# A change to a kernel

A Trainium2 kernel in raw Bass. Each change is traced through the code before it is run; then its result is given, and at the end why.

## The inputs

From the reference program:

~~~python
D_MODEL = 1024
BATCH = 1
SEQ = 512
DEPTH = 2
DEC_BATCH = 1
DEC_SEQ = 32
PAST_LEN = 512
CHUNK = 64
Q_BLOCK = 128
HEAD_DIM = 64
H_A = 8
H_B = 8
IDX_HEADS = 8
IDX_DIM = 64
IDX_TOPK_MAX = 256
H_C = 8
DK_C = 128
DV_C = 128
CONV_W = 4
D_FF = 4 * D_MODEL
REL_BUCKETS = 32
REL_MAX_DIST = 256
FFN_RES = 0.5
EPS = 1e-6
D_A = H_A * HEAD_DIM
D_B = H_B * HEAD_DIM
AB_SIZES = (D_A, D_A, D_A, IDX_HEADS * IDX_DIM, IDX_DIM, IDX_HEADS, D_B, D_B, D_B, H_B)
AB_IN = sum(AB_SIZES)
C_QKV = 2 * H_C * DK_C + H_C * DV_C
C_SIZES = (C_QKV, H_C * DV_C, H_C, H_C)
C_IN = sum(C_SIZES)
kernel_name = 'hybrid_dsa_fox_gdn_stream_step'
_drawn_inputs = setup_inputs
def setup_inputs(seed: int = 0) -> dict:
    key = jax.random.key(seed)
    ks = jax.random.split(key, 32)
    def nrm(k, shape, s):
        return s * jax.random.normal(k, shape, jnp.float32)
    dt = jnp.exp(jax.random.uniform(ks[20], (H_C,), jnp.float32, math.log(1e-3), math.log(1e-1)))
    return {
        'x_prompt': nrm(ks[0], (BATCH, SEQ, D_MODEL), 1.0),
        'x_sample': nrm(ks[1], (DEC_BATCH, DEC_SEQ, D_MODEL), 1.0),
        'cache_a_k': nrm(ks[2], (DEC_BATCH, PAST_LEN, H_A, HEAD_DIM), 1.0),
        'cache_a_v': nrm(ks[3], (DEC_BATCH, PAST_LEN, H_A, HEAD_DIM), 1.0),
        'cache_a_idx_k': nrm(ks[4], (DEC_BATCH, PAST_LEN, IDX_DIM), 1.0),
        'cache_b_k': nrm(ks[5], (DEC_BATCH, PAST_LEN, H_B, HEAD_DIM), 1.0),
        'cache_b_v': nrm(ks[6], (DEC_BATCH, PAST_LEN, H_B, HEAD_DIM), 1.0),
        'cache_b_logf': jax.nn.log_sigmoid(2.0 + nrm(ks[7], (DEC_BATCH, PAST_LEN, H_B), 1.0)),
        'state_c_conv': nrm(ks[8], (DEC_BATCH, CONV_W - 1, C_QKV), 1.0),
        'state_c_rec': nrm(ks[9], (DEC_BATCH, H_C, DK_C, DV_C), 0.2),
        'c_prompt': nrm(ks[10], (BATCH, D_MODEL), 1.0),
        'c_sample': nrm(ks[11], (DEC_BATCH, D_MODEL), 1.0),
        'rel_bias': nrm(ks[12], (REL_BUCKETS, H_A), 0.5),
        'ab_w_in': nrm(ks[13], (D_MODEL, AB_IN), D_MODEL ** -0.5),
        'ab_b_f': 2.0 + nrm(ks[14], (H_B,), 0.1),
        'ab_w_out': nrm(ks[15], (D_A + D_B, D_MODEL), (D_A + D_B) ** -0.5),
        'gdn_w_in': nrm(ks[16], (D_MODEL, C_IN), D_MODEL ** -0.5),
        'gdn_conv_w': nrm(ks[17], (CONV_W, C_QKV), CONV_W ** -0.5),
        'gdn_A_log': jnp.log(jax.random.uniform(ks[18], (H_C,), jnp.float32, 1.0, 16.0)),
        'gdn_dt_bias': dt + jnp.log(-jnp.expm1(-dt)),
        'gdn_norm_w': 1.0 + nrm(ks[19], (DV_C,), 0.1),
        'gdn_w_out': nrm(ks[21], (H_C * DV_C, D_MODEL), (H_C * DV_C) ** -0.5),
        'norm_pre': 1.0 + nrm(ks[22], (DEPTH, 3, D_MODEL), 0.1),
        'norm_post': 1.0 + nrm(ks[23], (DEPTH, 3, D_MODEL), 0.1),
        'ada_w': nrm(ks[24], (DEPTH, D_MODEL, 9 * D_MODEL), 0.5 * D_MODEL ** -0.5),
        'ada_b': nrm(ks[25], (DEPTH, 9 * D_MODEL), 0.01),
        'ffn_w_gate': nrm(ks[26], (DEPTH, 2, D_MODEL, D_FF), D_MODEL ** -0.5),
        'ffn_w_up': nrm(ks[27], (DEPTH, 2, D_MODEL, D_FF), D_MODEL ** -0.5),
        'ffn_w_down': nrm(ks[28], (DEPTH, 2, D_FF, D_MODEL), D_FF ** -0.5),
    }
def setup_inputs(seed=0):
    import zlib
    import numpy as np
    out = dict(_drawn_inputs(seed))
    spreads = {}
    factors = {'cache_b_logf': 2.707}
    for name, (base, spread) in spreads.items():
        noise = np.random.default_rng([zlib.crc32(name.encode()), seed]).standard_normal(out[name].shape)
        drawn = base * np.exp(spread * noise) if base else spread * noise
        out[name] = jnp.asarray(drawn.astype(out[name].dtype))
    for name, factor in factors.items():
        out[name] = (out[name] * factor).astype(out[name].dtype)
    return out
~~~

## The kernel

This version passes the check below. Parts that the changes do not touch are left out, as marked.

~~~python
from contextlib import ExitStack
import numpy as np
import concourse.bass as bass
from concourse import mybir
F32 = mybir.dt.float32
F32R = mybir.dt.float32r
ALU = mybir.AluOpType
ACT = mybir.ActivationFunctionType
AX = mybir.AxisListType
P = 128
D = 1024
TP, TS = 512, 32
T = TP + TS
HT = T // 2
KD = D // P
DFF = 4 * D
KB = DFF // D
LAYERS, SUBS = 2, 3
# ... lines 19 to 27 left out
FFN_PAIRS = KB * (KD + KD // 2)
# ... lines 29 to 32 left out
UNITS = 2 * PAIRS
SLOTS = 4
# ... lines 35 to 46 stand in the diff
                    ("ffn2", FFN_PAIRS), ("gdn_in", GDN_PAIRS), ("gdn_out", OUT_PAIRS), ("ffn3", FFN_PAIRS)):
        out[name] = at
        at += n
    assert at == PAIRS and PAIRS % 2 == 0
    return out
FIRST = first_pairs()
Z_IK, Z_W, Z_IQ, Z_KA, Z_QA, Z_VA, Z_KB, Z_QB, Z_VB = 0, 1, 2, 6, 10, 14, 18, 22, 26
# ... lines 54 to 58 left out
ARENA = 25600
# ... lines 60 to 63 left out
CHUNKS = TP // CHUNK
# ... lines 65 to 68 left out
class Cutter:
    def __init__(self, flat, at=0):
        self.flat, self.at = flat, at
    def __call__(self, dims, **sizes):
        n = int(np.prod(list(sizes.values())))
        got = self.flat[:, self.at:self.at + n]
        self.at += n
        assert self.at <= self.flat.shape[1], self.at
        return got.rearrange(f"p ({dims}) -> p {dims}", **sizes) if len(sizes) > 1 else got
def build(nc, io):
    with ExitStack() as ctx:
        def sb(name, shape, dt=F32):
            return ctx.enter_context(nc.sbuf_tensor(name, shape, dt))
        def sem(name):
            return ctx.enter_context(nc.semaphore(name))
# ... lines 84 to 94 left out
        mod = sb("mod", [P, ADA_TILES, 2])
        c_t = sb("c_t", [P, KD, 2])
        ada_b = sb("ada_b", [P, ADA_TILES])
        g_pre = sb("g_pre", [P, LAYERS * SUBS * KD])
        g_post = sb("g_post", [P, LAYERS * SUBS * KD])
        scale_in = sb("scale_in", [P, LAYERS * SUBS, KD, 2])
        gate_out = sb("gate_out", [P, LAYERS * SUBS, KD, 2])
        spare = nc.alloc_sbuf_tensor_at("spare", [P, 2 * KD * T], F32, offset=hid_at)
        spare_h = nc.alloc_sbuf_tensor_at("spare_h", [P, 2 * KD * T], F32, offset=h_at)
        rel_sb = sb("rel_sb", [32, NH])
        diag_mask = sb("diag_mask", [P, P])
        tail_mask = sb("tail_mask", [P, TS])
        sel = sb("sel", [P, NH])
        b_f = sb("b_f", [P, 1])
        norm_col = sb("norm_col", [P, 1])
# ... lines 110 to 114 left out
        ones = sb("ones", [P, P])
        ident = sb("ident", [P, P])
        one_col = sb("one_col", [P, 1])
        eps_col = sb("eps_col", [P, 1])
        arena = sb("arena", [P, ARENA])
        cut = Cutter(arena)
        y = cut("k t", k=KD, t=T)
        sq = cut("k t", k=2, t=T)
        tmp = cut("k t", k=2, t=T)
        h32 = cut("k t", k=2, t=T)
# ... lines 125 to 132 stand in the diff
        scores[0] = cut("n", n=P)
        p_turned = cut("r b q", r=2, b=5, q=P)
# ... lines 135 to 138 left out
        fb = Cutter(arena, Z_VA * T)("m", m=REL)
        onehot = Cutter(arena, Z_VB * T)("m", m=REL)
        cut = Cutter(arena, Z_IQ * T)
        neg_logits = cut("r t", r=2, t=T)
        probs = cut("r t", r=2, t=T)
        cut = Cutter(spare[:])
# ... lines 145 to 149 left out
        bias_s = relu
        fox_qs = cut("r q", r=2, q=P)
# ... lines 152 to 160 stand in the diff
        conv_at = cut.at
        g_mask = cut("k n", k=4 + LEVELS, n=P)
# ... lines 163 to 172 left out
        ends = cut("c", c=CHUNKS + 1)
# ... lines 174 to 179 left out
        cut = Cutter(arena, conv_at)
# ... lines 181 to 183 left out
        cut = Cutter(spare[:])
# ... lines 185 to 190 left out
        cut = Cutter(spare[:])
        w_neg = cut("h t", h=NH, t=T)
        qk_t = cut("h t", h=NH, t=TP)
        cut = Cutter(spare_h[:])
        low, low_m, inv, inv_t, t2, k_beta, v_beta = (cut("u n", u=2, n=TP) for _ in range(7))
        cut = Cutter(spare_h[:])
        state_q = cut("h e", h=NH, e=P)
        v_new = cut("c h n", c=2, h=NH, n=P)
        cut = Cutter(spare[:])
        g_sq, g_out = cut("r t", r=2, t=T), cut("r t", r=2, t=T)
        g_rstd = cut("h t", h=NH, t=T)
        psum = ctx.enter_context(nc.psum_tensor("psum", [P, 8, 512], F32))
        def halves(bank):
            return psum[:, bank:bank + 2, 0:HT]
        def split(ap):
            return ap.rearrange("p (b t) -> p b t", b=2)
        in_loaded = sem("in_loaded")
        out_stored = sem("out_stored")
        w_loaded = [sem(f"w_loaded{s}") for s in range(SLOTS)]
        w_rounded = sem("w_rounded")
# ... lines 211 to 221 stand in the diff
        ada_added = sem("ada_added")
        c_ready = sem("c_ready")
        consts = sem("consts")
        cond_ready = sem("cond_ready")
# ... lines 226 to 268 left out
        state_stored = sem("state_stored")
# ... lines 270 to 320 left out
        g_rstd_ready = sem("g_rstd_ready")
        g_own = sem("g_own")
# ... lines 323 to 329 stand in the diff
                for h in range(NH if i != "s" else 2):
                    items.append((mixer, i, h))
# ... lines 332 to 334 left out
        for e, (mixer, i, h) in enumerate(items):
# ... lines 336 to 366 left out
        steps = ["s"] + list(range(CHUNKS))
# ... lines 368 to 377 left out
        def scores_after(m):
# ... lines 379 to 394 stand in the diff
                for s in range(SLOTS):
                    sp.wait_ge(unit_done, SLOTS * i + s - SLOTS + 1)
                    sp.dma_start(raw[:, s], io["w_stream"][SLOTS * i + s]).then_inc(w_loaded[s], 16)
            sp.wait_ge(x_ready, KD * LAYERS * SUBS)
            sp.dma_start(io["y_t"].rearrange("(k p) t -> p k t", p=P), x[:]).then_inc(out_stored, 16)
            sp.wait_ge(out_stored, 16)
            sp.wait_ge(state_stored, 16 * 9)
            sp.wait_ge(logf_stored, 16)
# ... lines 403 to 409 left out
        def _(pe):
            def ada_product():
# ... lines 412 to 436 stand in the diff
                pe.wait_ge(bank_free[u], n + 1)
                for k in range(KD):
                    if ready:
                        ready(k)
# ... lines 441 to 480 left out
            def ffn(f, n0, n_pre):
# ... lines 482 to 484 left out
                def downs(kb, first):
                    def ready(k):
                        pe.wait_ge(hid_ready, KD * (KB * f + kb) + k + 1)
# ... lines 488 to 495 stand in the diff
                with pe.Fori(1, KD // 2) as j:
# ... lines 497 to 499 left out
                with pe.Fori(1, KB) as kb:
                    first = n0 + kb * (FFN_PAIRS // KB)
                    with pe.Fori(0, KD // 2) as j:
                        gate_up(first + 2 * j, n0 % 2)
                        gate_up(first + 2 * j + 1, (n0 + 1) % 2)
                    downs(kb, first)
# ... lines 506 to 513 stand in the diff
            norm_sum(2)
            def product(first, pairs, hi, lo, ready=None):
                if ready:
                    first_pair(first, hi, lo, ready)
                n, end = first + bool(ready), first + pairs
# ... lines 519 to 522 left out
                            unit(1, n + 2 * i + at, (n + at) % 2, hi, lo)
                if (end - n) % 2:
# ... lines 525 to 530 stand in the diff
                                   start=True, stop=True)
                mm.then_inc(rel_made, 1)
            def turn_weights(first):
                pe.wait_ge(bank_free[0], first + 2 + 2)
                pe.wait_ge(bank_free[1], first + 2 + 2)
# ... lines 536 to 747 left out
            def gdn_turn(q, at, free, done):
# ... lines 749 to 751 left out
                mm.then_inc(done, 1)
            def gdn_level(q, l):
                u, b = q % 2, 4 * (q % 2)
                tiles = [slice(t * P, (t + 1) * P) for t in range(tiles_of(q))]
# ... lines 756 to 766 left out
            def gdn_level_ends(q, l):
                u, b = q % 2, 4 * (q % 2)
                tiles = [slice(t * P, (t + 1) * P) for t in range(tiles_of(q))]
# ... lines 770 to 789 left out
            def recur_v(n, g):
# ... lines 791 to 793 left out
                for j in range(QUAD):
                    h = QUAD * g + j
                    if c == "s":
                        m, r, t, to = TS, TS * j, slice(TP, T), psum[TS * j:TS * (j + 1), g, 0:P]
                    else:
                        m, r, t = CHUNK, CHUNK * (c % 2), slice(CHUNK * c, CHUNK * (c + 1))
                        to = psum[r:r + m, g, j * P:(j + 1) * P]
# ... lines 801 to 803 left out
            def recur_kv(n, g):
                c = steps[n]
                pe.wait_ge(v_new_ready, 2 * n + g + 1)
                for j in range(QUAD):
                    h = QUAD * g + j
                    if c == "s":
                        r = slice(TS * j, TS * (j + 1))
                        kd, v, at, to = kdec_s[r, g, :], v_new_s[r, g, :], (TS * j, 0), psum[:, 4 + j, g * P:(g + 1) * P]
                    else:
                        kd, v, at = gz[:, GZ_K + h, c // 2 * P:(c // 2 + 1) * P], v_new[:, c % 2, h, :], (0, 0)
                        to = psum[:, 4 + g, j * P:(j + 1) * P]
                    mm = pe.matmul(to, kd, v, start=True, stop=True, tile_position=at)
                mm.then_inc(kv_made, 1)
            def recur_o(n, g):
# ... lines 818 to 821 left out
                for j in range(QUAD):
# ... lines 823 to 829 left out
                    to = psum[:, out_bank(n, g), j * m:(j + 1) * m]
# ... lines 831 to 833 left out
            def gated_norm_sums():
                pe.wait_ge(state_new, 2 * len(steps))
# ... lines 836 to 887 left out
        def _(act):
            def round_weight(c, kb=0):
# ... lines 890 to 892 left out
                act.wait_ge(w_loaded[s], 16 * (kb * (BLOCK_UNITS // SLOTS) + c // SLOTS + 1))
                act.activation(w_hi[:, s], raw[:, s], ACT.Copy).then_inc(w_rounded, 1)
            def round_behind(first):
                return lambda k: round_weight(first + k + AHEAD)
            def squares(n, src, ready=None, then=None):
                for k in range(KD):
                    if ready:
                        ready(k)
                    if KD * n + k >= 2:
                        act.wait_ge(sq_summed, KD * n + k - 1)
                    if k == KD - 1 and (n % 2 or n == 0):
                        act.preload_act_table_set(LN_EXP)
                    act.activation(sq[:, k % 2], src[:, k], ACT.Square).then_inc(sq_ready, 1)
                    if then and k:
                        then(k - 1)
                if then:
                    then(KD - 1)
# ... lines 910 to 914 left out
            def y_squares(n, ready, behind):
# ... lines 916 to 918 left out
                act.wait_ge(cond_ready, 2 * (n // 2) + 2)
# ... lines 920 to 924 left out
            def rsqrt_mean(n):
# ... lines 926 to 929 left out
                act.activation(split(lnv), halves(4), ACT.Ln, bias=eps_col[:], scale=1.0 / D).then_inc(ln_done, 1)
                act.wait_ge(ln_done, n + 1)
                act.activation(rstd, lnv, ACT.Exp, scale=-0.5).then_inc(rstd_ready, 1)
            def modulate(n, sub):
                for k in range(KD):
# ... lines 935 to 937 left out
                    for to in (h32[:, k % 2], h_hi[:, k])[:2 - k % 2]:
                        for g, (a, b) in enumerate(GROUPS):
                            op = act.activation(to[:, a:b], tmp[:, k % 2, a:b], ACT.Identity,
# ... lines 941 to 957 stand in the diff
                        for u in range(2):
                            round_weight(2 * (n0 + j) + u + AHEAD, kb)
                    if not last:
                        for m in range(KD):
                            round_weight(2 * (n0 + KD) + m + AHEAD, kb)
                with act.Fori(0, KB - 1) as kb:
                    block_of(kb, False)
# ... lines 965 to 984 stand in the diff
            ffn(0, FIRST["ffn0"])
            y_squares(1, lambda k: y_evacuated(FIRST["ffn0"], k), rounds_last(FIRST["ffn0"]))
            rsqrt_mean(1)
            squares(2, x, lambda k: x_added(0, k))
# ... lines 989 to 994 left out
            def store(name, src):
                act.dma_start(io[name].rearrange("(k p) t -> p k t", p=P), src).then_inc(state_stored, 16)
            def spread_rel():
# ... lines 998 to 1002 left out
                act.dma_start(bass.AP(io["rel_spread"].tensor, 0, [[REL_AT, NH], [REL + 1, P], [1, REL]]),
                              fb[0:NH, :].unsqueeze(1).broadcast_to([NH, P, REL])).then_inc(rel_spread, 16)
# ... lines 1005 to 1019 left out
            def weights_out():
# ... lines 1021 to 1023 left out
                act.activation(wi_tok[0:TS, 4, :], psum[0:TS, 7, 0:NH], ACT.Copy, scale=NH ** -0.5).then_inc(wi_ready, 1)
# ... lines 1025 to 1072 left out
            def forget_logs():
# ... lines 1074 to 1076 left out
                steps = ((v, z[r, Z_W, :], ACT.Identity, dict(bias=b_f[r, :])), (a, v, ACT.Abs, {}),
                         (ex, a, ACT.Exp, dict(scale=-1.0)), (ln, ex, ACT.Ln, dict(bias=one_col[r, :])))
                for k, (to, of, func, how) in enumerate(steps):
                    act.activation(to, of, func, **how).then_inc(fox_own, 1)
                    act.wait_ge(fox_own, k + 1)
            n0 = FIRST["ab_in"]
            act.dma_start(onehot[0:32, :], io["onehot"]).then_inc(onehot_loaded, 16)
            act.dma_start(cache_ik, io["cache_ik"]).then_inc(cache_loaded["ik"], 16)
            load_cache("A")
            act.dma_start(fox_f[FOX_ROW:FOX_ROW + NH, TP:2 * TP], io["cache_logf"]).then_inc(fox_loaded, 16)
# ... lines 1087 to 1089 left out
            for m in range(6, Z_TILES):
# ... lines 1091 to 1102 left out
                if m == SCORE_UNITS + 4:
                    act.wait_ge(fox_copied, 1)
                    act.dma_start(io["b_logf"], fox_w[FOX_ROW:FOX_ROW + NH, 0, :]).then_inc(logf_stored, 16)
# ... lines 1106 to 1111 left out
            act.dma_start(io["a_ik"], z[0:HD, Z_IK, :]).then_inc(state_stored, 16)
# ... lines 1113 to 1122 left out
            def pre_norm(n, norm):
                squares(norm, x, lambda k: x_added(n - 1, k))
                rsqrt_mean(norm)
                modulate(n, n)
            def feed_forward(f, n, norm, name):
                pre_norm(n, norm)
# ... lines 1129 to 1137 stand in the diff
            pre_norm(4, 8)
            n0 = FIRST["gdn_in"]
            done = [0]
            def in_turn(ins):
                done[0] += 1
                ins.then_inc(row_own, 1)
                act.wait_ge(row_own, done[0])
            def one_plus_exp(v, to):
                in_turn(act.activation(to, v, ACT.Abs))
                in_turn(act.activation(to, to, ACT.Exp, scale=-1.0))
                act.activation(to, to, ACT.Ln, bias=one_col[:]).then_inc(rows_lin, 1)
# ... lines 1149 to 1156 left out
            def conv_store(m):
                act.wait_ge(conv_done, m + 1)
                act.activation(gz[:, m, 0:TP], conv_acc[:, m % 2], ACT.Silu).then_inc(conv_silu, 1)
# ... lines 1160 to 1164 left out
            def gate_out_silu(j):
                m = QKV + j
                act.wait_ge(unit_done, 2 * n0 + m + 3)
                act.activation(split(gz[:, GZ_G + j]), halves(2 * (m % 2)), ACT.Silu).then_inc(bank_free[m % 2], 1)
# ... lines 1169 to 1174 left out
            act.activation(split(row_b), halves(2), ACT.Copy).then_inc(bank_free[1], 1)
# ... lines 1176 to 1192 left out
            act.activation(gz[:, 0:QKV, TP:T], conv_sum, ACT.Silu).then_inc(sample_silu, 1)
# ... lines 1194 to 1198 left out
            act.dma_start(io["p_conv"].rearrange("(k p) j -> p k j", p=P), conv_last).then_inc(state_stored, 16)
            act.dma_start(io["s_conv"].rearrange("(k p) j -> p k j", p=P), conv_s[:, :, TS:]).then_inc(state_stored, 16)
            act.wait_ge(lens_summed, 2 * NH + 1)
            act.dma_start(g_mask, io["g_mask"]).then_inc(gdn_masks, 16)
            act.dma_start(state_s, io["state_rec"].rearrange("h d e -> d h e")).then_inc(gdn_state, 16)
            act.preload_act_table_set(LN_EXP)
            act.activation(row_lr[:, 0:TP], psum[:, 4, :], ACT.Ln, bias=eps_col[:])
            act.activation(row_lr[:, TP:T], psum[:, 5, 0:TS], ACT.Ln, bias=eps_col[:]).then_inc(lens_ln, 1)
# ... lines 1207 to 1210 left out
            act.activation(ends, ends, ACT.Exp).then_inc(rows_exp, 1)
# ... lines 1212 to 1214 left out
            act.activation(keys_s.rearrange("p (h n) -> p h n", n=TS), rows_c[:, TP:T].unsqueeze(1)
                           .broadcast_to([P, 4, TS]), ACT.Copy).then_inc(rows_exp, 1)
# ... lines 1217 to 1239 left out
            def gdn_copy(q, l):
                u, n, b = q % 2, size(q), 4 * (q % 2)
                act.wait_ge(t2_made, level_at(q, l) + 1)
                act.activation(t2[:, u, 0:n], psum[:, b + 3, 0:n], ACT.Copy).then_inc(t2_copied, 1)
            def gdn_solved(q):
                u, n, b = q % 2, size(q), 4 * (q % 2)
                act.wait_ge(wu_made, q + 1)
                if q < NH:
                    act.activation(w_neg[:, q, 0:TP], psum[:, b + 2, :], ACT.Copy, scale=-1.0)
                    act.activation(gz[:, GZ_V + q, 0:TP], psum[:, b + 3, :], ACT.Copy).then_inc(wu_out, 1)
                else:
                    act.activation(w_neg[:, sample_heads(q), TP:T], as_heads(psum[:, b + 2, 0:P]), ACT.Copy, scale=-1.0)
                    act.activation(u_s[:, q - NH, :], psum[:, b + 3, 0:P], ACT.Copy).then_inc(wu_out, 1)
            act.wait_ge(state_stored, 16 * 7)
# ... lines 1254 to 1267 left out
            for n, c in enumerate(steps):
                m, t = (TS, slice(TP, T)) if c == "s" else (CHUNK, slice(CHUNK * c, CHUNK * (c + 1)))
                for g in range(2):
                    act.wait_ge(o_made, 2 * n + g + 1)
                    act.activation(gz[:, GZ_Q + QUAD * g:GZ_Q + QUAD * (g + 1), t],
                                   psum[:, out_bank(n, g), 0:QUAD * m].rearrange("p (h t) -> p h t", t=m),
                                   ACT.Copy).then_inc(o_out, 1)
            act.wait_ge(o_out, 2 * len(steps))
# ... lines 1276 to 1287 left out
            act.wait_ge(state_new, 2 * len(steps))
            act.dma_start(io["p_rec"].rearrange("h d e -> d h e"), state_p).then_inc(state_stored, 16)
            act.dma_start(io["s_rec"].rearrange("h d e -> d h e"), state_s).then_inc(state_stored, 16)
# ... lines 1291 to 1295 left out
        def _(dve):
# ... lines 1297 to 1301 left out
            dve.memset(one_col[:], 1.0).then_inc(consts, 1)
            dve.memset(rstd, 0.0).then_inc(bank_free[0], 1)
# ... lines 1304 to 1345 stand in the diff
                    if k < KD:
                        if KD * n + k >= 2:
                            dve.wait_ge(h32_ready, KD * n + k - 1)
                        dve.tensor_tensor(tmp[:, k % 2], x[:, k], rstd, ALU.mult).then_inc(scaled, 1)
# ... lines 1350 to 1356 left out
            def y_squares(n, k):
# ... lines 1358 to 1360 left out
                else:
                    dve.wait_ge(sq_summed, KD * n + k)
                    dve.tensor_tensor(tmp[:, 0], tmp[:, 0], sq[:, k % 2], ALU.add).then_inc(sq_summed, 1)
            def ffn(f, n0, n_norm):
                def block_of(kb, begins, ends):
                    q = KD * (KB * f + kb)
                    for j in range(KD):
                        n = n0 + kb * (3 * KD // 2) + j
                        dve.wait_ge(unit_done, 2 * n + 2)
                        dve.wait_ge(bank_free[0], n + 2)
                        dve.tensor_tensor(split(h32[:, j % 2]), split(silu[:, j % 2]), halves(2), ALU.mult)\
                            .then_inc(bank_free[1], 1)
                        dve.wait_ge(bank_free[1], n + 2)
                        dve.tensor_copy(hid_hi[:, j], h32[:, j % 2]).then_inc(hid_rounded, 1)
# ... lines 1375 to 1382 stand in the diff
                        if begins:
                            op = dve.tensor_copy(split(y[:, m]), halves(2 * (m % 2)))
# ... lines 1385 to 1395 stand in the diff
                block_of(KB - 1, False, True)
                y_squares(n_norm, KD - 1)
            def y_copied(first, n_norm):
                for m in range(KD):
                    dve.wait_ge(unit_done, 2 * first + m + 1)
# ... lines 1401 to 1404 left out
            def add_branch(n, n_norm):
                dve.wait_ge(rstd_ready, n_norm + 1)
                for k in range(KD):
                    dve.wait_ge(y_gated, KD * n + k + 1)
                    dve.tensor_tensor(y[:, k], y[:, k], rstd, ALU.mult).then_inc(y_scaled, 1)
                    dve.wait_ge(y_scaled, KD * n + k + 1)
                    dve.tensor_tensor(x[:, k], x[:, k], y[:, k], ALU.add).then_inc(x_ready, 1)
# ... lines 1412 to 1477 left out
            def normal(e):
# ... lines 1479 to 1482 left out
                dve.tensor_scalar(probs[:, e % 2, 0:n], probs[:, e % 2, 0:n], p_inv[:, e % 2:e % 2 + 1], None,
                                  ALU.mult).then_inc(p_ready, 1)
            def outputs(e):
# ... lines 1486 to 1489 left out
                if i == "s":
                    to, src = (slice(k0, k0 + 4), slice(TP, T)), psum[:, 6 + g % 2, 0:P].rearrange("p (k t) -> p k t", k=4)
                else:
                    to, src = (k0 + h // 2, slice(i * P, (i + 1) * P)), psum[:, 6 + g % 2, 0:P]
                dve.tensor_copy(h_hi[:, to[0], to[1]], src).then_inc(o_rounded, 1)
# ... lines 1495 to 1524 left out
            def forget_sums():
# ... lines 1526 to 1542 left out
                for h in range(NH):
                    j, c = h // 2, h % 2
                    op = dve.tensor_scalar(fox_qs[r0, c, TS * j:TS * (j + 1)], fox_fq[r0, TP:T], sel[r0, h:h + 1], None,
                                           ALU.mult)
                then(op)
            def forget_queries(i):
                if i:
# ... lines 1550 to 1558 stand in the diff
            masks()
            for _ in range(SAMPLE_EARLY):
                choose_eight("s")
# ... lines 1562 to 1580 stand in the diff
                if m >= 2:
                    dve.wait_ge(conv_silu, m - 1)
                acc = conv_acc[:, m % 2]
                then(dve.tensor_scalar(acc, conv_in[:, m % 2, 0:TP], conv_w[:, m, 0:1], None, ALU.mult))
# ... lines 1585 to 1604 left out
            def decay_rows():
# ... lines 1606 to 1614 left out
                dve.tensor_copy(ends[:, CHUNKS:], row_g[:, T - 1:T]).then_inc(rows_ready, 1)
# ... lines 1616 to 1659 left out
            def gdn_decay(q):
                u, n, b = q % 2, size(q), 4 * (q % 2)
                dve.wait_ge(kk_exp, q + 1)
                dve.tensor_tensor(low[:, u, 0:n], psum[:, b, 0:n], t2[:, u, 0:n], ALU.mult).then_inc(kk_decayed, 1)
                dve.wait_ge(kq_exp, q + 1)
                dve.tensor_tensor(qk_t[:, q, :] if q < NH else qk_s[:, q - NH, :], psum[:, b + 2, 0:n],
                                  low_m[:, u, 0:n], ALU.mult).then_inc(kq_decayed, 1)
# ... lines 1667 to 1680 left out
            def gdn_scale(q, l):
# ... lines 1682 to 1690 left out
                elif l == 3:
                    dve.tensor_tensor(as_tiles(gz[:, GZ_K + q, 0:TP]) if q < NH else kdec_s[:, q - NH:q - NH + 1, :],
                                      as_tiles(f), column(ROW_D, q), ALU.mult).then_inc(k_scaled, 1)
# ... lines 1694 to 1775 left out
            dve.wait_ge(o_out, 2 * len(steps))
# ... lines 1777 to 1797 left out
def arrays(i):
# ... lines 1799 to 1811 left out
    qa, ka, va, qi, ki, wi, qb, kb, vb, fl = np.split(
# ... lines 1813 to 1820 left out
    sel = np.zeros((P, NH), f)
    sel[heads, heads] = 1
    sel[FOX_ROW + heads, heads] = 1
    q = np.arange(P)
    b_f = np.zeros((P, 1), f)
# ... lines 1826 to 1855 left out
    out = {
# ... lines 1857 to 1865 left out
        "diag_mask": np.where(q[None, :] <= q[:, None], 0, NEG).astype(f),
        "tail_mask": np.where(np.arange(TS)[None, :] <= (q % TS)[:, None], 0, NEG).astype(f),
        "sel": sel,
        "b_f": b_f,
        "cache_ik": np.concatenate([flat("cache_a_idx_k").T] * 2, 0),
        "cache_A_k": flat("cache_a_k").T,
        "cache_A_v": flat("cache_a_v"),
# ... lines 1873 to 1880 stand in the diff
        "conv_w": i["gdn_conv_w"].reshape(CW, QKV, P).transpose(2, 1, 0),
        "conv_before": i["state_c_conv"][0].reshape(CW - 1, QKV, P).transpose(2, 1, 0),
        "state_rec": i["state_c_rec"][0],
        "g_mask": np.stack(g_mask, 1),
        "norm_col": i["gdn_norm_w"][:, None],
        "w_stream": np.concatenate(stream, 0),
    }
    return {k: np.ascontiguousarray(v) for k, v in out.items()}
def kernel(**inputs):
# ... lines 1890 to 1892 left out
    ins = {f"in_{name}": a for name, a in arrays({k: np.asarray(v) for k, v in inputs.items()}).items()}
    io = {name[3:]: nc.dram_tensor(name, list(a.shape), mybir.dt.from_np(a.dtype), kind="ExternalInput").ap()
# ... lines 1895 to 1900 stand in the diff
    got = {name: np.asarray(r[f"out_{name}"]) for name in OUTS}
    out = []
    for group, t in (("p", slice(0, TP)), ("s", slice(TP, T))):
        n = t.stop - t.start
        heads = {name: got[name].T[t].reshape(1, n, NH, HD) for name in ("a_k", "a_v", "b_k", "b_v")}
# ... lines 1906 to 1908 left out
    return tuple(np.ascontiguousarray(a) for a in (out[0][0], out[1][0], *out[0][1], *out[1][1]))
~~~

## The check

Each version is built for the chip and then run in the instruction-level simulator with its race detector on. The run must end, and the outputs must be finite and agree with the reference within bounds. A version can fail by a data race, a semaphore race, a deadlock, NaN or inf, wrong values, a read of memory that it has not written, or a refusal by the build. The simulator fills memory that was never written with NaN and refuses most reads of bytes that still belong to an earlier tile.

## Change 1, to the kernel above

~~~diff
--- before.py
+++ after.py
@@ -35,12 +35,13 @@
 AHEAD = SLOTS - 1
 BLOCK_UNITS = 2 * FFN_PAIRS // KB
 ADA_TILES = LAYERS * 9 * KD
-ADA_HALF = 6 * P
-ADA_PARTS = (2, 2, 1, 0)
-ADA_HALVES = LAYERS * 9 * D // ADA_HALF
-ADA_HEAD = 2
-ADA_FIRST_HALF = (4, 12, 20, 0)
-ADA_CHUNKS_BEFORE = (1, 5, 9, 13)
+ADA_PE = 6
+ADA_DVE = 2 * KD - ADA_PE
+ADA_HEAD = ADA_PE + ADA_DVE
+ADA_SLOTS = 4
+ADA_STEPS = ((2,) * KD, (2, 1) * (KD // 2), (1, 0) * (KD // 2), (0,) * KD)
+ADA_BEFORE = tuple(KB * sum(map(sum, ADA_STEPS[:f])) for f in range(5))
+assert ADA_HEAD + ADA_BEFORE[4] == ADA_TILES and not any(sum(steps) % ADA_SLOTS for steps in ADA_STEPS)
 def first_pairs():
     at, out = 0, {}
     for name, n in (("ffn0", FFN_PAIRS), ("ab_in", AB_PAIRS), ("ab_out", OUT_PAIRS), ("ffn1", FFN_PAIRS),
@@ -125,8 +126,10 @@
         silu = cut("k t", k=2, t=T)
         rstd = cut("t", t=T)
         lnv = cut("t", t=T)
-        ada_w = cut("k n", k=KD, n=2 * ADA_HALF)
-        ada_sum = cut("c n", c=2, n=2 * ADA_HALF)
+        c_all = cut("g d", g=2, d=D)
+        ada_w = cut("s d", s=ADA_DVE, d=D)
+        ada_junk = cut("g d", g=2, d=D)
+        ada_sum = cut("n g", n=max(ADA_DVE, 2 * KD), g=2)
         cut = Cutter(arena)
         z = cut("k t", k=Z_TILES, t=T)
         scores = {1: cut("n", n=256), 2: cut("n", n=384), 3: cut("n", n=512), "s": cut("n", n=NK_S)}
@@ -152,9 +155,9 @@
         fox_w = Cutter(arena, Z_IQ * T)("r t", r=4, t=T)
         fox_f = Cutter(spare[:], 4 * TP + 5 * TP + TP)("t", t=TP + NK_S)
         fox_fq = z[:, Z_W, :]
-        ada_second = [spare[:, k * 2 * ADA_HALF:(k + 1) * 2 * ADA_HALF] if k < 5 else
-                      spare_h[:, (k - 5) * 2 * ADA_HALF:(k - 4) * 2 * ADA_HALF] for k in range(KD)]
-        ada_rows = Cutter(arena, (KD + 4) * T)("n", n=2 * ADA_HALF)[0:2]
+        cut = Cutter(spare[:])
+        ada_nat = cut("k n", k=KD, n=ADA_PE * P)
+        ada_rows = cut("n", n=ADA_PE * P)[0:2]
         cut = Cutter(arena)
         gz = cut("k t", k=4 * NH, t=T)
         rows_r, rows_c, rows_e = cut("t", t=T), cut("t", t=T), cut("t", t=T)
@@ -211,11 +214,13 @@
         w_split = sem("w_split")
         unit_done = sem("unit_done")
         bank_free = [sem("bank_free0"), sem("bank_free1")]
-        ada_loaded = [sem(f"ada_loaded{k}") for k in range(KD)]
-        ada_second_loaded = [sem(f"ada_second_loaded{k}") for k in range(KD)]
+        ada_loaded = [sem(f"ada_loaded{k}") for k in range(ADA_DVE)]
+        ada_nat_loaded = [sem(f"ada_nat_loaded{k}") for k in range(KD)]
         c_loaded = sem("c_loaded")
+        c_stored = sem("c_stored")
+        c_again = sem("c_again")
+        x_loaded = sem("x_loaded")
         ada_used = sem("ada_used")
-        ada_turned = sem("ada_turned")
         ada_rows_made = sem("ada_rows_made")
         ada_rows_copied = sem("ada_rows_copied")
         ada_rows_turned = sem("ada_rows_turned")
@@ -323,7 +328,7 @@
         g_used = sem("g_used")
         g_ready = sem("g_ready")
         block = ctx.enter_context(nc.Block())
-        N_IN = 12
+        N_IN = 10
         items = []
         for mixer in "AB":
             for i in (0, 1, 2, 3, "s"):
@@ -379,16 +384,16 @@
             return range(3 * (m - 6), min(3 * (m - 5), len(score_items())))
         @block.sync
         def _(sp):
-            sp.dma_start(ada_b[:], io["ada_b"]).then_inc(in_loaded, 16)
-            sp.dma_start(g_pre[:], io["g_pre"]).then_inc(in_loaded, 16)
-            sp.dma_start(g_post[:], io["g_post"]).then_inc(in_loaded, 16)
-            sp.dma_start(x[:], io["x_t"].rearrange("(k p) t -> p k t", p=P)).then_inc(in_loaded, 16)
-            sp.dma_start(ident[:], io["ident"]).then_inc(in_loaded, 16)
-            for name, to in (("rel_bias", rel_sb), ("diag_mask", diag_mask), ("tail_mask", tail_mask), ("sel", sel),
-                             ("b_f", b_f), ("norm_col", norm_col)):
-                sp.dma_start(to[:], io[name]).then_inc(in_loaded, 16)
-            sp.dma_start(eps_col[:], io["eps"]).then_inc(in_loaded, 16)
-            sp.wait_ge(ada_second_loaded[KD - 3], 16)
+            sp.dma_start(c_t[:], io["c_t"]).then_inc(c_loaded, 16)
+            sp.dma_start(c_all, io["c_rows"].unsqueeze(0).broadcast_to([P, 2, D])).then_inc(c_loaded, 16)
+            sp.dma_start(ada_w[:, 0], io["ada_wt"][ADA_PE]).then_inc(ada_loaded[0], 16)
+            sp.dma_start(ada_nat[:, 0], io["ada_nat"][0]).then_inc(ada_nat_loaded[0], 16)
+            sp.dma_start(x[:], io["x_t"].rearrange("(k p) t -> p k t", p=P)).then_inc(x_loaded, 16)
+            for k in range(1, ADA_DVE):
+                sp.dma_start(ada_w[:, k], io["ada_wt"][ADA_PE + k]).then_inc(ada_loaded[k], 16)
+                if k < KD:
+                    sp.dma_start(ada_nat[:, k], io["ada_nat"][k]).then_inc(ada_nat_loaded[k], 16)
+            sp.wait_ge(ada_loaded[ADA_DVE - 2], 16)
             for s in range(SLOTS):
                 sp.dma_start(raw[:, s], io["w_stream"][s]).then_inc(w_loaded[s], 16)
             with sp.Fori(1, UNITS // SLOTS) as i:
@@ -412,25 +417,17 @@
                 for k in range(KD):
                     if k == KD // 2:
                         norm_sum(0)
-                    pe.wait_ge(ada_second_loaded[k], 16)
-                    for b in range(3):
-                        mm = pe.matmul(psum[0:2, b, :], c_t[:, k, :], ada_second[k][:, b * 512:(b + 1) * 512],
+                    pe.wait_ge(ada_nat_loaded[k], 16)
+                    for b, (at, to) in enumerate(((0, 512), (512, ADA_PE * P))):
+                        mm = pe.matmul(psum[0:2, b, 0:to - at], c_t[:, k, :], ada_nat[:, k, at:to],
                                        start=(k == 0), stop=(k == KD - 1))
                 mm.then_inc(ada_rows_made, 1)
             def ada_turn_rows():
                 pe.wait_ge(ada_rows_copied, 1)
-                for t in range(2 * ADA_HALF // P):
+                pe.wait_ge(in_loaded, 16 * N_IN)
+                for t in range(ADA_PE):
                     mm = pe.transpose(psum[:, 6, 2 * t:2 * t + 2], ada_rows[:, t * P:(t + 1) * P], ident[0:2, 0:2])
                 mm.then_inc(ada_rows_turned, 1)
-            def ada_total(c, parts, part):
-                pe.wait_ge(ada_used, 2 * KD * (c + 1))
-                products = [(t, g) for t in range(parts * ADA_HALF // P) for g in range(2)]
-                n = len(products) // 4
-                for t, g in products[part * n:(part + 1) * n]:
-                    mm = pe.matmul(psum[:, 7, 2 * t + g:2 * t + g + 1], ada_sum[:, g, t * P:(t + 1) * P],
-                                   ones[:, 0:1], start=True, stop=True)
-                if part == 3:
-                    mm.then_inc(ada_turned, 1)
             def unit(u, n, at, hi, lo, ready=None):
                 slot = 2 * at + u
                 pe.wait_ge(w_split, 2 * n + u + 1)
@@ -488,8 +485,6 @@
                     for j in range(KD // 2):
                         at = (n0 + j) % 2
                         unit(0, first + KD + j, at, hid_hi, hid_lo, None if j else ready)
-                        if ADA_PARTS[f]:
-                            ada_total(ADA_CHUNKS_BEFORE[f] + kb, ADA_PARTS[f], j)
                         unit(1, first + KD + j, at, hid_hi, hid_lo)
                 first_pair(n0, h_hi, h_lo, lambda k: pe.wait_ge(h_ready, KD * n_pre + k + 1))
                 gate_up(n0 + 1, (n0 + 1) % 2)
@@ -506,8 +501,6 @@
             pe.wait_ge(c_ready, 1)
             pe.wait_ge(consts, 2)
             ada_product()
-            for part in range(4):
-                ada_total(0, 2, part)
             ada_turn_rows()
             ffn(0, FIRST["ffn0"], 0)
             y_sum(1)
@@ -525,6 +518,7 @@
                     unit(0, end - 1, (end - 1) % 2, hi, lo)
                     unit(1, end - 1, (end - 1) % 2, hi, lo)
             def rel_bias():
+                pe.wait_ge(in_loaded, 16 * (N_IN + 1))
                 pe.wait_ge(onehot_loaded, 16)
                 for b in range(2):
                     mm = pe.matmul(psum[0:NH, 4 + b, 0:REL // 2], rel_sb[:], onehot[0:32, b * (REL // 2):(b + 1) * (REL // 2)],
@@ -941,17 +935,17 @@
                                                 scale=scale_in[:, sub, k, g:g + 1],
                                                 bias=mod[:, (sub * 3) * KD + k, g:g + 1])
                     op.then_inc(h32_ready, 1)
-            def ada_load(c, k, half, halves_in):
-                act.wait_ge(ada_used, 2 * (KD * (c - 1) + k + 1))
-                act.dma_start(ada_w[:, k, 0:halves_in * ADA_HALF].rearrange("p (h n) -> p h n", h=halves_in),
-                              io["ada_w"][bass.ds(half, halves_in), k].rearrange("h p n -> p h n"))\
-                    .then_inc(ada_loaded[k], 16)
+            def ada_load(f, kb, j):
+                first = ADA_BEFORE[f] + sum(ADA_STEPS[f][:j])
+                for i in range(first, first + ADA_STEPS[f][j]):
+                    n = i + kb * sum(ADA_STEPS[f])
+                    act.wait_ge(ada_used, 2 * (n + ADA_DVE - ADA_SLOTS + 1))
+                    act.dma_start(ada_w[:, i % ADA_SLOTS], io["ada_wt"][n + ADA_HEAD])\
+                        .then_inc(ada_loaded[i % ADA_SLOTS], 16)
             def ffn(f, n0):
                 def block_of(kb, last):
                     for j in range(KD):
-                        if ADA_PARTS[f]:
-                            g = ADA_PARTS[f]
-                            ada_load(ADA_CHUNKS_BEFORE[f] + kb, j, ADA_FIRST_HALF[f] + kb * g, g)
+                        ada_load(f, kb, j)
                         n = n0 + kb * (3 * KD // 2) + j
                         act.wait_ge(unit_done, 2 * n + 1)
                         act.activation(split(silu[:, j % 2]), halves(0), ACT.Silu).then_inc(bank_free[0], 1)
@@ -965,20 +959,22 @@
                 block_of(KB - 1, True)
             def rounds_last(n0):
                 return lambda k: round_weight(2 * (n0 + KD) + k + AHEAD, KB - 1)
-            act.dma_start(c_t[:], io["c_t"]).then_inc(c_loaded, 16)
-            for k in range(KD):
-                for c, to in enumerate((ada_w[:, k], ada_second[k])):
-                    act.dma_start(to.rearrange("p (h n) -> p h n", h=2),
-                                  io["ada_w"][2 * c:2 * c + 2, k].rearrange("h p n -> p h n"))\
-                        .then_inc((ada_loaded, ada_second_loaded)[c][k], 16)
-            act.wait_ge(c_loaded, 16)
-            act.activation(c_t[:], c_t[:], ACT.Silu).then_inc(c_ready, 1)
+            for name, to in (("eps", eps_col), ("ada_b", ada_b), ("g_pre", g_pre), ("g_post", g_post), ("ident", ident),
+                             ("diag_mask", diag_mask), ("tail_mask", tail_mask), ("sel", sel), ("b_f", b_f),
+                             ("norm_col", norm_col)):
+                act.dma_start(to[:], io[name]).then_inc(in_loaded, 16)
+            act.wait_ge(c_loaded, 32)
+            act.activation(c_t[:], c_t[:], ACT.Silu)
+            act.activation(c_all, c_all, ACT.Silu).then_inc(c_ready, 1)
+            act.wait_ge(x_loaded, 16)
+            squares(0, x)
             act.wait_ge(in_loaded, 16 * N_IN)
-            squares(0, x)
             rsqrt_mean(0)
             act.wait_ge(ada_rows_made, 1)
-            act.activation(ada_rows.rearrange("p (b n) -> p b n", b=3), psum[0:2, 0:3, :], ACT.Copy)\
-                .then_inc(ada_rows_copied, 1)
+            act.activation(ada_rows[:, 0:512], psum[0:2, 0, :], ACT.Copy)
+            act.activation(ada_rows[:, 512:], psum[0:2, 1, 0:ADA_PE * P - 512], ACT.Copy).then_inc(ada_rows_copied, 1)
+            act.dma_start(io["c_silu"], c_all[0:1]).then_inc(c_stored, 16)
+            act.dma_start(rel_sb[:], io["rel_bias"]).then_inc(in_loaded, 16)
             for c in range(AHEAD):
                 round_weight(c)
             modulate(0, 0)
@@ -1129,9 +1125,12 @@
                 ffn(f, FIRST[name])
                 y_squares(norm + 1, lambda k: y_evacuated(FIRST[name], k), rounds_last(FIRST[name]))
                 rsqrt_mean(norm + 1)
+            act.wait_ge(state_stored, 16 * 5)
+            act.wait_ge(c_stored, 16)
+            act.dma_start(c_all, io["c_silu"].broadcast_to([P, 2, D])).then_inc(c_again, 16)
             feed_forward(1, 2, 4, "ffn1")
             feed_forward(2, 3, 6, "ffn2")
-            act.wait_ge(ada_turned, 1 + 3 * KB)
+            act.wait_ge(ada_used, 2 * (ADA_TILES - ADA_PE))
             for name, to in (("strips", strips), ("g_sel", g_sel), ("g_col", g_col), ("conv_w", conv_w),
                              ("conv_before", conv_before)):
                 act.dma_start(to, io[name]).then_inc(gdn_loaded, 16)
@@ -1304,42 +1303,51 @@
             dve.memset(lnv, 0.0).then_inc(bank_free[1], 1)
             dve.memset(ones[:], 1.0).then_inc(consts, 1)
             dve.wait_ge(consts, 2)
-            def ada_step(c, k, parts, head=False):
-                n = parts * ADA_HALF
-                if k == 0 and not head:
-                    dve.wait_ge(ada_turned, c)
+            def ada_row_sums(slot, n, before):
                 for g in range(2):
-                    dve.wait_ge(ada_loaded[k], 16 * (c + 1))
-                    if k == 0:
-                        op = dve.tensor_scalar(ada_sum[:, g, 0:n], ada_w[:, k, 0:n], c_t[:, k, g:g + 1], None, ALU.mult)
-                    else:
-                        dve.wait_ge(ada_used, 2 * (KD * c + k - 1) + g + 1)
-                        op = dve.scalar_tensor_tensor(ada_sum[:, g, 0:n], ada_w[:, k, 0:n], c_t[:, k, g:g + 1],
-                                                      ada_sum[:, g, 0:n], ALU.mult, ALU.add)
-                    op.then_inc(ada_used, 1)
-            def ada_add(ready, at, parts, bank=7):
-                tiles = parts * ADA_HALF // P
-                dve.wait_ge(*ready)
-                dve.tensor_tensor(mod[:, bass.ds(at, tiles), :], psum[:, bank, 0:2 * tiles].rearrange("p (t g) -> p t g", g=2),
-                                  ada_b[:, bass.ds(at, tiles)].unsqueeze(2).broadcast_to([P, tiles, 2]), ALU.add)\
-                    .then_inc(ada_added, 1)
-            def conditions(s):
+                    if not isinstance(before, int) or before:
+                        dve.wait_ge(ada_used, 2 * before + g - 1)
+                    dve.tensor_tensor_reduce(ada_junk[:, g], ada_w[:, slot], c_all[:, g], 1.0, 0.0, ALU.mult, ALU.add,
+                                             ada_sum[:, n, g:g + 1]).then_inc(ada_used, 1)
+            def ada_step(f, kb, j):
+                done = sum(ADA_STEPS[f][:j])
+                for m in range(done, done + ADA_STEPS[f][j]):
+                    i = ADA_BEFORE[f] + m
+                    dve.wait_ge(ada_loaded[i % ADA_SLOTS], 16 * (i // ADA_SLOTS + 2 + kb * (sum(ADA_STEPS[f]) // ADA_SLOTS)))
+                    ada_row_sums(i % ADA_SLOTS, m, ADA_DVE + i + kb * sum(ADA_STEPS[f]))
+            def ada_add(first, n):
+                dve.wait_ge(ada_used, 2 * (first + n - ADA_PE))
+                dve.tensor_tensor(mod[:, bass.ds(first, n)], ada_sum[:, 0:n],
+                                  ada_b[:, bass.ds(first, n)].unsqueeze(2).broadcast_to([P, n, 2]), ALU.add)                    .then_inc(ada_added, 1)
+            def scale_condition(s):
                 g1 = g_pre[:, s * KD:(s + 1) * KD].unsqueeze(2).broadcast_to([P, KD, 2])
-                g2 = g_post[:, s * KD:(s + 1) * KD].unsqueeze(2).broadcast_to([P, KD, 2])
                 dve.scalar_tensor_tensor(scale_in[:, s], mod[:, (3 * s + 1) * KD:(3 * s + 2) * KD], 1.0, g1,
                                          ALU.add, ALU.mult).then_inc(cond_ready, 1)
+            def gate_condition(s):
+                g2 = g_post[:, s * KD:(s + 1) * KD].unsqueeze(2).broadcast_to([P, KD, 2])
                 weight = 1.0 if s % SUBS == 1 else 0.5
                 dve.scalar_tensor_tensor(gate_out[:, s], mod[:, (3 * s + 2) * KD:(3 * s + 3) * KD], weight, g2,
                                          ALU.mult, ALU.mult).then_inc(cond_ready, 1)
-                dve.wait_ge(cond_ready, 2 * s + 2)
+            def conditions(f):
+                dve.wait_ge(ada_added, 2 + KB * (f + 1))
+                if f == 0:
+                    gate_condition(0)
+                for s in ((1, 2), (3, 4), (5,))[f]:
+                    scale_condition(s)
+                    gate_condition(s)
+                dve.wait_ge(cond_ready, (6, 10, 12)[f])
             dve.wait_ge(c_ready, 1)
-            for k in range(KD):
-                ada_step(0, k, 2, head=True)
+            for k in range(ADA_DVE):
+                dve.wait_ge(ada_loaded[k], 16)
+                ada_row_sums(k, k, k)
             dve.wait_ge(in_loaded, 16 * N_IN)
-            ada_add((ada_turned, 1), 0, 2)
-            ada_add((ada_rows_turned, 1), 2 * ADA_HALF // P, 2, 6)
-            dve.wait_ge(ada_added, ADA_HEAD)
-            conditions(0)
+            dve.wait_ge(ada_rows_turned, 1)
+            dve.tensor_tensor(mod[:, 0:ADA_PE], psum[:, 6, 0:2 * ADA_PE].rearrange("p (t g) -> p t g", g=2),
+                              ada_b[:, 0:ADA_PE].unsqueeze(2).broadcast_to([P, ADA_PE, 2]), ALU.add).then_inc(ada_added, 1)
+            ada_add(ADA_PE, ADA_DVE)
+            dve.wait_ge(ada_added, 2)
+            scale_condition(0)
+            dve.wait_ge(cond_ready, 1)
             def normalise(n, n_norm):
                 dve.wait_ge(rstd_ready, n_norm + 1)
                 for k in range(KD + 1):
@@ -1375,8 +1383,11 @@
                         dve.wait_ge(hid_rounded, q + j + 1)
                         dve.tensor_tensor(hid_lo[:, j], h32[:, j % 2], hid_hi[:, j].bitcast(F32), ALU.subtract)\
                             .then_inc(hid_ready, 1)
-                        if ADA_PARTS[f]:
-                            ada_step(ADA_CHUNKS_BEFORE[f] + kb, j, ADA_PARTS[f])
+                        ada_step(f, kb, j)
+                    if f < 3:
+                        ada_add(ADA_HEAD + ADA_BEFORE[f] + kb * sum(ADA_STEPS[f]), sum(ADA_STEPS[f]))
+                    if ends and f < 3:
+                        conditions(f)
                     for m in range(KD):
                         n = n0 + kb * (3 * KD // 2) + KD + m // 2
                         dve.wait_ge(unit_done, 2 * n + m % 2 + 1)
@@ -1385,11 +1396,10 @@
                         else:
                             op = dve.tensor_tensor(split(y[:, m]), split(y[:, m]), halves(2 * (m % 2)), ALU.add)
                         op.then_inc(bank_free[m % 2], 1)
-                        if m == KD - 1 and ADA_PARTS[f]:
-                            ada_add((ada_turned, ADA_CHUNKS_BEFORE[f] + kb + 1), 6 * ADA_FIRST_HALF[f] + kb * (6 * ADA_PARTS[f]),
-                                    ADA_PARTS[f])
                         if ends and m:
                             y_squares(n_norm, m - 1)
+                if f == 1:
+                    dve.wait_ge(c_again, 16)
                 block_of(0, True, False)
                 with dve.Fori(1, KB - 1) as kb:
                     block_of(kb, False, False)
@@ -1550,9 +1560,6 @@
                     dve.wait_ge(logits_done, first_item["B"] + NH * i)
                 dve.tensor_tensor(fox_q[0:NH], fox_fq[0:NH, i * P:(i + 1) * P].unsqueeze(1).broadcast_to([NH, NH, P]),
                                   sel[0:NH, :].unsqueeze(2).broadcast_to([NH, NH, P]), ALU.mult).then_inc(fox_ready, 1)
-            dve.wait_ge(ada_added, ADA_HEAD + KB)
-            conditions(1)
-            conditions(2)
             normalise(1, 2)
             fox_selectors()
             add_scores()
@@ -1562,19 +1569,15 @@
             dve.wait_ge(logf_stored, 16)
             attention("A")
             attention("B")
+            dve.wait_ge(state_stored, 16 * 5)
             y_copied(FIRST["ab_out"], 3)
             add_branch(1, 3)
             normalise(2, 4)
             ffn(1, FIRST["ffn1"], 5)
             add_branch(2, 5)
-            dve.wait_ge(ada_added, ADA_HEAD + 2 * KB)
-            conditions(3)
-            conditions(4)
             normalise(3, 6)
             ffn(2, FIRST["ffn2"], 7)
             add_branch(3, 7)
-            dve.wait_ge(ada_added, ADA_HEAD + 3 * KB)
-            conditions(5)
             normalise(4, 8)
             def convolve(m):
                 dve.wait_ge(bank_free[m % 2], FIRST["gdn_in"] + (m + 2) // 2 + 2)
@@ -1873,8 +1876,9 @@
         "cache_B_k": flat("cache_b_k").T,
         "cache_B_v": flat("cache_b_v"),
         "cache_logf": flat("cache_b_logf").T,
-        "ada_w": i["ada_w"].reshape(LAYERS, KD, P, ADA_HALVES // LAYERS, ADA_HALF).transpose(0, 3, 1, 2, 4)
-                 .reshape(ADA_HALVES, KD, P, ADA_HALF),
+        "c_rows": np.stack([i["c_prompt"][0], i["c_sample"][0]], 0),
+        "ada_nat": i["ada_w"][0, :, 0:ADA_PE * P].reshape(KD, P, ADA_PE * P),
+        "ada_wt": i["ada_w"].transpose(0, 2, 1).reshape(ADA_TILES, P, D),
         "strips": strips,
         "g_sel": g_sel,
         "g_col": g_col,
@@ -1895,6 +1899,7 @@
           for name, a in ins.items()}
     for name, shape in OUTS.items():
         io[name] = nc.dram_tensor(f"out_{name}", list(shape), F32, kind="ExternalOutput").ap()
+    io["c_silu"] = nc.dram_tensor("c_silu", [1, 2, D], F32, kind="Internal").ap()
     io["rel_spread"] = nc.dram_tensor("rel_spread", [NH, REL_AT], F32, kind="Internal").ap()
     build(nc, io)
     r = run_bass_kernel_spmd(nc, [ins], core_ids=[0]).results[0]
~~~

### Trace

1. Hunks, in order.
 - Constants: `ADA_PE = 6`, `ADA_DVE = 10`, `ADA_HEAD = 16`, `ADA_SLOTS = 4`, plus the per-step tile counts.
 - Arena cut: `c_all`, a ten-slot `ada_w`, `ada_junk`, `ada_sum`.
 - `spare`: `ada_nat` and `ada_rows` replace `ada_second`.
 - Semaphores: `ada_nat_loaded`, `c_stored`, `c_again`, `x_loaded` are new; `ada_turned` goes; `N_IN` becomes 10.
 - SP: loads c, `ada_w`, `ada_nat` and x, then `raw`.
 - PE: the head product covers 6 tiles (banks 0, 1); rows turn into bank 6; `ada_total` (bank 7) goes; `rel_bias` waits for an eleventh load.
 - ACT: `ada_load` per tile; ten small loads; silu of `c_all`; a store to `c_silu`; a late `rel_sb` load; a reload of `c_all`.
 - DVE: `tensor_tensor_reduce` row sums, `ada_add`, split conditions, waits on `c_again` and `state_stored`.
 - Host: `c_rows`, `ada_nat`, `ada_wt`, internal DRAM `c_silu`.

2. Constants. The step sums are 16, 12, 4, 0, so with KB = 4 `ADA_BEFORE` = (0, 64, 112, 128, 128). `ADA_TILES` = 2·9·8 = 144 = 16 + 128. Each sum divides by 4, so the assert holds.

3. Space. y takes 4352 words; sq, tmp, h32 and silu take 1088 each; rstd and lnv take 544 each, which gives 9792. `c_all` ends at 11840, `ada_w` at 22080, `ada_junk` at 24128 and `ada_sum` (16·2) at 24160, below 25600. In `spare`, 8·768 + 768 = 6912 is below 8704. Both fit.

4. Are slots overwritten too early? `ada_load` waits `2 * (n + ADA_DVE - ADA_SLOTS + 1)` = 2(n+7). The previous tenant of slot n%4 is tile n−4, complete at 2(10+n−4+1) = 2(n+7). For n = 0 the tenant is head tile 0, complete at 2, and the wait is 14. For n = 127 the wait is 268, matching tile 123. Closed.

5. Are the load counts right? DVE waits `16 * (i // ADA_SLOTS + 2 + kb * ...)`. Tile 0 waits 32 (head load plus one). Tile 16 (f 0, kb 1, m 0) waits 16·(0+2+4) = 96; slot 0 has then had the head load and tiles 0, 4, 8, 12, 16, six loads. Tile 127 is m = 3 in f 2, kb 3: i = 115, 16·(28+2+3) = 528; slot 3 has had the head load and 32 tiles. Closed.

6. Can ACT and DVE lock in `ffn`? At f 0, j = 2, ACT loads tile 4 and needs tile 0 summed. DVE sums tile 0 at j = 0, after the silu that ACT issued at j = 0. At f 1, kb 1, j = 0, tiles 76 and 77 need 72 and 73, summed at j = 5 and 6 of the previous block. No cycle.

7. `ada_junk` reuse: tile k, g = 0 waits 2k−1, which is the earlier write of `ada_junk[:, 0]`; g = 1 waits 2k. Both inputs and the outputs are SBUF tensors starting at partition 0. The two inputs thus share a quadrant, so the hang that the Trainium skill's VectorE page describes does not arise. The Trainium skill does not say what argument order `tensor_tensor_reduce` takes in this builder.

8. `ada_add` waits 2(first+n−6): head 20; f 0 kb 0: first = 16, n = 16, 52 = 2·26. Final 276 equals ACT's `2 * (ADA_TILES - ADA_PE)`. `ada_added` reaches 2, 6, 10, 14, matching `2 + KB * (f + 1)`. Tiles 16–79 cover gate 0 and subs 1 and 2; up to 127 covers subs 3 and 4; up to 143 covers sub 5. `cond_ready` runs 1, 6, 10, 12.

9. Does any waiter still expect `cond_ready` 2 early? `y_squares(1)` waits `2 * (n // 2) + 2` = 2, and gate 0 is built at the end of the ffn0 hidden loop, before the last downs are copied out. The first lines of `modulate` are left out. Its operand `tmp` comes from `normalise`, behind `dve.wait_ge(cond_ready, 1)`.

10. `in_loaded`: ten loads from ACT, then `rel_sb` as the eleventh. It is issued after ACT passed `act.wait_ge(in_loaded, 16 * N_IN)`, so it cannot stand in for one of the ten. PE waits `16 * (N_IN + 1)` before `rel_sb` is read. x is separately waited by ACT, and DVE reads it behind `rstd_ready`. Closed.

11. Head product: PE waits `c_ready`. The `c_t` silu has no increment but precedes the `c_all` silu on ACT's FIFO, whose completion raises it. Banks 0 and 1 are read by ACT before `modulate`, and the first gate matmul waits `h_ready`. `ada_rows` in `spare` is consumed before DVE passes `ada_rows_turned`, before hid is written. Closed.

12. `c_silu` store: `act.dma_start(io["c_silu"], c_all[0:1]).then_inc(c_stored, 16)`. Is the source complete? ACT waited `ada_rows_made`, which PE raises after waiting `c_ready`. Yes.

13. Is the source left alone until the store has read it? `c_all` holds arena words 9792–11839. `z` has tiles of 544 words from 0, and 18·544 = 9792, so `c_all` is z tiles 18 to 21, the keys at `Z_KB = 18`. The ab_in product fills them after ffn0. The writing lines are left out, but those tiles are a stored result and must be written there. `c_stored` is a new name, so no unprinted, unchanged line can wait on it. Its only wait is `act.wait_ge(c_stored, 16)` before the `c_again` reload, after the whole mixer.

14. Could another semaphore order them? The `rel_sb` load follows on the same ACT queue and PE waits for it. The Trainium skill's DMA page states that completion is not FIFO per issuing engine, and that a later DMA's full count says nothing of an earlier one's engines. So that load does not vouch for the store. By time the store should be long done, as ffn0 lies between, but nothing orders the z writes of partition 0 behind its read. The suspicion stands: a write after read without an edge.

15. The reload itself: ACT waits `state_stored` 16·5 (the a_k, a_v, a_ik, b_k, b_v stores; the conv and rec stores make up 9) and `c_stored`. DVE waits `c_again` before ffn1. ffn2 follows with `c_all` intact. The added DVE wait before `y_copied` needs only those five stores; those whose issuing lines are left out cannot be placed exactly.

16. Weighing: counts, slots, space and conditions close. What remains is the `c_silu` store against the overwrite of z tiles 18–21, whose only wait comes after the overwrite. The values would come out right in practice, so the failure depends on the detector treating an unwaited DMA read as unordered, which the completion rule supports. The forecast is a data race on that SBUF region, with real doubt because the gap in time is large.

Verdict before the run: it fails with a data race (chance of passing: 45 in 100).

### Result

The version passed the check. It also gave the right result on a Trainium2 chip.

## Why change 1 passed

A near version failed with a data race:

~~~text
RaceCondition: Single-core race (core 0)
WRITE(arena) without proper synchronization with prior op WRITE(arena) which is DVE instruction #5, but this WRITE is only synchronized with DVE instructions through #4.
Prior Instruction I-16258 : DVE TENSOR_TENSOR_REDUCE wait:S[ada_loaded0]>=16 out=[dt.float32@arena_set+22080:[[25600, 128], [1, 1024]], dt.float32@mod_set+12:[[288, 128], [1, 1]]] in=[dt.float32@arena_set+11840:[[25600, 128], [1, 1024]], dt.float32@arena_set+9792:[[25600, 128], [1, 1024]], 0, 1] isa_opcode=174 verify=True op_name=TENSOR_TENSOR_REDUCE rd1_en=True subdim=0 shape=CustomDveShape.TTSS imm2=0.0 row=1 perf_max=0 stateful=False 
[cut]
~~~

From that version to this one (the hunks that bear on the fault; 4 others are left out):

~~~diff
--- before.py
+++ after.py
@@ -129,5 +129,6 @@
         c_all = cut("g d", g=2, d=D)
         ada_w = cut("s d", s=ADA_DVE, d=D)
-        ada_junk = cut("d", d=D)
+        ada_junk = cut("g d", g=2, d=D)
+        ada_sum = cut("n g", n=max(ADA_DVE, 2 * KD), g=2)
         cut = Cutter(arena)
         z = cut("k t", k=Z_TILES, t=T)
@@ -1304,19 +1304,20 @@
             dve.memset(ones[:], 1.0).then_inc(consts, 1)
             dve.wait_ge(consts, 2)
-            def ada_row_sums(slot, tile):
+            def ada_row_sums(slot, n, before):
                 for g in range(2):
-                    op = dve.tensor_tensor_reduce(ada_junk, ada_w[:, slot], c_all[:, g], 1.0, 0.0, ALU.mult, ALU.add,
-                                                  mod[:, tile, g:g + 1])
-                op.then_inc(ada_used, 1)
+                    if not isinstance(before, int) or before:
+                        dve.wait_ge(ada_used, 2 * before + g - 1)
+                    dve.tensor_tensor_reduce(ada_junk[:, g], ada_w[:, slot], c_all[:, g], 1.0, 0.0, ALU.mult, ALU.add,
+                                             ada_sum[:, n, g:g + 1]).then_inc(ada_used, 1)
             def ada_step(f, kb, j):
-                first = ADA_BEFORE[f] + sum(ADA_STEPS[f][:j])
-                for i in range(first, first + ADA_STEPS[f][j]):
+                done = sum(ADA_STEPS[f][:j])
+                for m in range(done, done + ADA_STEPS[f][j]):
+                    i = ADA_BEFORE[f] + m
                     dve.wait_ge(ada_loaded[i % ADA_SLOTS], 16 * (i // ADA_SLOTS + 2 + kb * (sum(ADA_STEPS[f]) // ADA_SLOTS)))
-                    ada_row_sums(i % ADA_SLOTS, ADA_HEAD + i + kb * sum(ADA_STEPS[f]))
-            def ada_bias(first, last):
-                n = last - first
-                dve.wait_ge(ada_used, last - ADA_PE)
-                dve.tensor_tensor(mod[:, first:last], mod[:, first:last],
-                                  ada_b[:, first:last].unsqueeze(2).broadcast_to([P, n, 2]), ALU.add).then_inc(ada_added, 1)
+                    ada_row_sums(i % ADA_SLOTS, m, ADA_DVE + i + kb * sum(ADA_STEPS[f]))
+            def ada_add(first, n):
+                dve.wait_ge(ada_used, 2 * (first + n - ADA_PE))
+                dve.tensor_tensor(mod[:, bass.ds(first, n)], ada_sum[:, 0:n],
+                                  ada_b[:, bass.ds(first, n)].unsqueeze(2).broadcast_to([P, n, 2]), ALU.add)                    .then_inc(ada_added, 1)
             def scale_condition(s):
                 g1 = g_pre[:, s * KD:(s + 1) * KD].unsqueeze(2).broadcast_to([P, KD, 2])
@@ -1341,10 +1340,10 @@
             for k in range(ADA_DVE):
                 dve.wait_ge(ada_loaded[k], 16)
-                ada_row_sums(k, ADA_PE + k)
+                ada_row_sums(k, k, k)
             dve.wait_ge(in_loaded, 16 * N_IN)
             dve.wait_ge(ada_rows_turned, 1)
             dve.tensor_tensor(mod[:, 0:ADA_PE], psum[:, 6, 0:2 * ADA_PE].rearrange("p (t g) -> p t g", g=2),
                               ada_b[:, 0:ADA_PE].unsqueeze(2).broadcast_to([P, ADA_PE, 2]), ALU.add).then_inc(ada_added, 1)
-            ada_bias(ADA_PE, ADA_HEAD)
+            ada_add(ADA_PE, ADA_DVE)
             dve.wait_ge(ada_added, 2)
             scale_condition(0)
~~~

The easiest place to break is the discarded output of `tensor_tensor_reduce`: twenty head sums and every later pair write `ada_junk`. The checker's rule, as the message and the repair show it, is that a later DVE write to the same bytes must be synchronized with the earlier DVE write; being on one engine does not suffice.

Two lines meet it. `ada_junk = cut("g d", g=2, d=D)` gives each g its own row, and `dve.wait_ge(ada_used, 2 * before + g - 1)` precedes each sum. Counting sums from 0, tile k, group g is number 2k+g; the wait covers numbers up to 2k+g-2, the last writer of that row. Tile 0 needs no wait because its two sums use different rows. For this count every sum increments `ada_used`.

The near version had one row, no such wait, and an increment only on the g = 1 sum. Its message names the g = 0 sum of slot 0: inputs at words 11840 (`ada_w`) and 9792 (`c_all`), output at 22080 (`ada_junk`), `mod` at +12, tile 6. The second write is not named; it is likely the g = 1 sum that follows. Nothing printed reads `ada_junk`, so harm on a chip from that pair is unlikely; the near version is not run there.

The trace in hindsight. Step 7 closed the deciding place correctly. The forecast went wrong at step 14, "So that load does not vouch for the store." The page says that of a later DMA on one engine and the other 15 engines of an earlier DMA on 16; step 14 made it general, and here the store only has to finish reading `c_all`. The Trainium skill's DMA page says that on one queue of one SDMA engine a later descriptor's completion guarantees that an earlier one has finished reading.

By that page's choice of k, a 32-row `rel_sb` load uses all 16 engines, which include those of the `c_silu` store ahead of it on ACT. PE's `pe.wait_ge(in_loaded, 16 * (N_IN + 1))` therefore also covers the store's read. Whether every write of z tiles 18 to 21 follows `rel_bias` is not printed, so the edge is not proved; the runs reported no fault there.

Step 3 placed `ada_sum`, but no step visited its reuse: its index m restarts at 0 in each block. The previous `ada_add` is earlier on DVE, and `dve.wait_ge(hid_rounded, q + j + 1)` waits for a still later DVE copy before the next sum.

To carry over. When successive DVE instructions write a scratch output that nobody reads, check that each write waits for the last write of the same bytes. When a DMA's source is to be overwritten, ask whether its read is finished, which the DMA page orders differently from its write.
